# A change to a kernel

A Trainium2 kernel in Tile. Each change is traced through the code before it is run; then its result is given, and at the end why.

## The reference

~~~python
import math
import jax, jax.numpy as jnp
from jax import lax
import numpy as np
D_MODEL = 1024
BATCH = 1
SEQ = 256
DEPTH = 1
DEC_BATCH = 1
DEC_SEQ = 2048
PAST_LEN = 512
GRID_W = 64
N_HEADS = 4
HEAD_DIM = 64
V_DIM = 2 * HEAD_DIM
ATTN_WIDTH = N_HEADS * V_DIM
QK_WIDTH = N_HEADS * 2 * HEAD_DIM
N_FOUR_GROUPS = 4
FOUR_GROUP = 128
FOUR_WIDTH = N_FOUR_GROUPS * FOUR_GROUP
PROJ_WIDTH = 2 * QK_WIDTH + ATTN_WIDTH + FOUR_WIDTH
MIX_WIDTH = ATTN_WIDTH + FOUR_WIDTH
D_FF = 4 * D_MODEL
ROPE_BASE = 10000.0
ROPE_AXIS_DIM = HEAD_DIM // 2
Q_BLOCK = 128
EPS = 1e-6
kernel_name = "hybrid_diffattn_fnet_prefix_dit_step"
def rms_norm(x, g):
    xf = x.astype(jnp.float32)
    y = xf * lax.rsqrt(jnp.mean(xf * xf, axis=-1, keepdims=True) + EPS)
    return (y * g.astype(jnp.float32)).astype(x.dtype)
def adaln(cvec, w_mod, b_mod):
    m = jax.nn.silu(cvec) @ w_mod + b_mod
    return jnp.split(m[:, None, :], 6, axis=-1)
def rope_tables(n):
    rows = n // GRID_W
    row = jnp.broadcast_to(jnp.arange(rows)[:, None], (rows, GRID_W)).reshape(n).astype(jnp.float32)
    col = jnp.broadcast_to(jnp.arange(GRID_W)[None, :], (rows, GRID_W)).reshape(n).astype(jnp.float32)
    inv = ROPE_BASE ** (-jnp.arange(0, ROPE_AXIS_DIM, 2, dtype=jnp.float32) / ROPE_AXIS_DIM)
    ang_r = (row[:, None] * inv)[:, None, None, :]
    ang_c = (col[:, None] * inv)[:, None, None, :]
    return jnp.cos(ang_r), jnp.sin(ang_r), jnp.cos(ang_c), jnp.sin(ang_c)
def rotate_half_pairs(x, cos, sin):
    x1, x2 = jnp.split(x, 2, axis=-1)
    cos = cos.astype(x.dtype)
    sin = sin.astype(x.dtype)
    return jnp.concatenate([x1 * cos - x2 * sin, x2 * cos + x1 * sin], axis=-1)
def apply_axial_rope(x, tables):
    cos_r, sin_r, cos_c, sin_c = tables
    xr, xc = jnp.split(x, 2, axis=-1)
    return jnp.concatenate([rotate_half_pairs(xr, cos_r, sin_r), rotate_half_pairs(xc, cos_c, sin_c)], axis=-1)
def project(h, w_in, q_g, k_g):
    b, n, _ = h.shape
    p = h @ w_in
    q, k, v, f = jnp.split(p, [QK_WIDTH, 2 * QK_WIDTH, 2 * QK_WIDTH + ATTN_WIDTH], axis=-1)
    q = rms_norm(q.reshape(b, n, N_HEADS, 2, HEAD_DIM), q_g)
    k = rms_norm(k.reshape(b, n, N_HEADS, 2, HEAD_DIM), k_g)
    v = v.reshape(b, n, N_HEADS, V_DIM)
    f = f.reshape(b, n, N_FOUR_GROUPS, FOUR_GROUP)
    return q, k, v, f
def diff_lambda(lq1, lk1, lq2, lk2, lam_init):
    l1 = jnp.exp(jnp.sum(lq1.astype(jnp.float32) * lk1.astype(jnp.float32)))
    l2 = jnp.exp(jnp.sum(lq2.astype(jnp.float32) * lk2.astype(jnp.float32)))
    return l1 - l2 + lam_init
def diff_attention(q, k, v, lam):
    b, nq, h, _, dh = q.shape
    nblk = nq // Q_BLOCK
    scale = 1.0 / math.sqrt(dh)
    qb = q.reshape(b, nblk, Q_BLOCK, h, 2, dh).transpose(1, 0, 2, 3, 4, 5)
    def one_block(qblk):
        s = jnp.einsum('bqhmd,bkhmd->bhmqk', qblk, k).astype(jnp.float32) * scale
        p = jax.nn.softmax(s, axis=-1)
        a = p[:, :, 0] - lam * p[:, :, 1]
        return jnp.einsum('bhqk,bkhe->bqhe', a.astype(v.dtype), v)
    o = lax.map(one_block, qb)
    return o.transpose(1, 0, 2, 3, 4).reshape(b, nq, h, V_DIM)
def fourier_mix(f, w_four):
    b, n, _, _ = f.shape
    spec = jnp.fft.fft2(f.astype(jnp.float32), axes=(1, 3), norm='ortho').real.astype(f.dtype)
    return jnp.einsum('bngc,gce->bnge', spec, w_four).reshape(b, n, FOUR_WIDTH)
def merge(attn, four, subln_g, lam_init, w_out):
    b, n = attn.shape[:2]
    a = rms_norm(attn, subln_g) * (1.0 - lam_init)
    return jnp.concatenate([a.reshape(b, n, ATTN_WIDTH), four], axis=-1) @ w_out
def sq_relu_mlp(h, w1, w2):
    return jnp.square(jax.nn.relu(h @ w1)) @ w2
def setup_inputs(seed: int = 0) -> dict:
    key = jax.random.key(seed)
    ks = jax.random.split(key, 24)
    f32 = jnp.float32
    nrm = lambda k, shape, s: (jax.random.normal(k, shape, f32) * s)
    return {
        'x_prompt': nrm(ks[0], (BATCH, SEQ, D_MODEL), 1.0),
        'x_sample': nrm(ks[1], (DEC_BATCH, DEC_SEQ, D_MODEL), 1.0),
        'c': nrm(ks[2], (DEC_BATCH, D_MODEL), 1.0),
        'cache_k': nrm(ks[3], (DEC_BATCH, DEPTH, PAST_LEN, N_HEADS, 2, HEAD_DIM), 1.0),
        'cache_v': nrm(ks[4], (DEC_BATCH, DEPTH, PAST_LEN, N_HEADS, V_DIM), 1.0),
        'c_ctx': nrm(ks[5], (D_MODEL,), 1.0),
        'w_mod': nrm(ks[6], (DEPTH, D_MODEL, 6 * D_MODEL), 0.5 * D_MODEL ** -0.5),
        'b_mod': nrm(ks[7], (DEPTH, 6 * D_MODEL), 0.02),
        'norm1_g': 1.0 + nrm(ks[8], (DEPTH, D_MODEL), 0.02),
        'w_in': nrm(ks[9], (DEPTH, D_MODEL, PROJ_WIDTH), D_MODEL ** -0.5),
        'q_norm_g': 1.0 + nrm(ks[10], (DEPTH, HEAD_DIM), 0.02),
        'k_norm_g': 1.0 + nrm(ks[11], (DEPTH, HEAD_DIM), 0.02),
        'lambda_q1': nrm(ks[12], (DEPTH, HEAD_DIM), 0.1),
        'lambda_k1': nrm(ks[13], (DEPTH, HEAD_DIM), 0.1),
        'lambda_q2': nrm(ks[14], (DEPTH, HEAD_DIM), 0.1),
        'lambda_k2': nrm(ks[15], (DEPTH, HEAD_DIM), 0.1),
        'subln_g': 1.0 + nrm(ks[16], (DEPTH, V_DIM), 0.02),
        'w_four': nrm(ks[17], (DEPTH, N_FOUR_GROUPS, FOUR_GROUP, FOUR_GROUP), FOUR_GROUP ** -0.5),
        'w_out': nrm(ks[18], (DEPTH, MIX_WIDTH, D_MODEL), MIX_WIDTH ** -0.5),
        'norm2_g': 1.0 + nrm(ks[19], (DEPTH, D_MODEL), 0.02),
        'w1': nrm(ks[20], (DEPTH, D_MODEL, D_FF), D_MODEL ** -0.5),
        'w2': nrm(ks[21], (DEPTH, D_FF, D_MODEL), D_FF ** -0.5),
    }
def reference(x_prompt, x_sample, c, cache_k, cache_v, c_ctx, w_mod, b_mod, norm1_g, w_in,
              q_norm_g, k_norm_g, lambda_q1, lambda_k1, lambda_q2, lambda_k2, subln_g,
              w_four, w_out, norm2_g, w1, w2):
    xp = x_prompt
    xs = x_sample
    tables = rope_tables(xs.shape[1])
    new_k, new_v = [], []
    for l in range(DEPTH):
        lam_init = 0.8 - 0.6 * math.exp(-0.3 * l)
        lam = diff_lambda(lambda_q1[l], lambda_k1[l], lambda_q2[l], lambda_k2[l], lam_init)
        sh1, sc1, g1, sh2, sc2, g2 = adaln(c_ctx[None, :], w_mod[l], b_mod[l])
        h = rms_norm(xp, norm1_g[l]) * (1 + sc1) + sh1
        q, k, v, f = project(h, w_in[l], q_norm_g[l], k_norm_g[l])
        attn = diff_attention(q, k, v, lam)
        mix = merge(attn, fourier_mix(f, w_four[l]), subln_g[l], lam_init, w_out[l])
        xp = xp + g1 * mix
        h = rms_norm(xp, norm2_g[l]) * (1 + sc2) + sh2
        xp = xp + g2 * sq_relu_mlp(h, w1[l], w2[l])
        new_k.append(k)
        new_v.append(v)
        sh1, sc1, g1, sh2, sc2, g2 = adaln(c, w_mod[l], b_mod[l])
        h = rms_norm(xs, norm1_g[l]) * (1 + sc1) + sh1
        q, k, v, f = project(h, w_in[l], q_norm_g[l], k_norm_g[l])
        q = apply_axial_rope(q, tables)
        k = apply_axial_rope(k, tables)
        k_all = jnp.concatenate([cache_k[:, l].astype(k.dtype), k], axis=1)
        v_all = jnp.concatenate([cache_v[:, l].astype(v.dtype), v], axis=1)
        attn = diff_attention(q, k_all, v_all, lam)
        mix = merge(attn, fourier_mix(f, w_four[l]), subln_g[l], lam_init, w_out[l])
        xs = xs + g1 * mix
        h = rms_norm(xs, norm2_g[l]) * (1 + sc2) + sh2
        xs = xs + g2 * sq_relu_mlp(h, w1[l], w2[l])
    new_cache_k = jnp.stack(new_k, axis=1)
    new_cache_v = jnp.stack(new_v, axis=1)
    return (xp, xs, new_cache_k, new_cache_v)
_drawn_inputs = setup_inputs
def setup_inputs(seed=0):
    import zlib
    import numpy as np
    out = dict(_drawn_inputs(seed))
    spreads = {}
    factors = {'cache_k': 4.783,
     'cache_v': 4.024,
     'norm1_g': 3.117,
     'q_norm_g': 8.0,
     'k_norm_g': 2.759,
     'lambda_q1': 8.0,
     'lambda_k1': 3.667,
     'lambda_q2': 64.0,
     'lambda_k2': 8.0,
     'subln_g': 23.943,
     'norm2_g': 6.17}
    for name, (base, spread) in spreads.items():
        noise = np.random.default_rng([zlib.crc32(name.encode()), seed]).standard_normal(out[name].shape)
        drawn = base * np.exp(spread * noise) if base else spread * noise
        out[name] = __import__('jax').numpy.asarray(drawn.astype(out[name].dtype))
    for name, factor in factors.items():
        out[name] = (out[name] * factor).astype(out[name].dtype)
    return out
~~~

## The kernel

This version passes the check below. Parts that the changes do not touch are left out, as marked.

~~~python
import math
from contextlib import ExitStack
import numpy as np
import concourse.bass as bass
import concourse.tile as tile
from concourse import mybir
from concourse.masks import make_identity
F32 = mybir.dt.float32
F32R = mybir.dt.float32r
AF = mybir.ActivationFunctionType
ALU = mybir.AluOpType
AX = mybir.AxisListType
# ... lines 13 to 16 left out
KD = D // P
# ... lines 18 to 31 left out
def body(tc, a, out):
    nc = tc.nc
    ctx = ExitStack()
    with ctx:
# ... lines 36 to 66 left out
        nlam = cst("nlam", [P, 1])
# ... lines 68 to 98 left out
        def setup_gains(pool, lq):
# ... lines 100 to 107 left out
            nc.vector.tensor_reduce(ls, lq[:, 0:2, :], axis=AX.X, op=ALU.add)
            nc.scalar.activation(ls, ls, AF.Exp)
            nc.vector.tensor_sub(nlam, ls[:, 1:2], ls[:, 0:1])
            nc.vector.tensor_scalar_add(nlam, nlam, -LAM_INIT)
# ... lines 112 to 130 left out
        def mod_group_v(t2, pps, gi, w):
            pm = pps.tile([P, 4, 2], F32, tag="pm", name=f"pm{gi}")
            for s in range(2):
                acc = t2(f"macc{gi}_{s}")
                for k in range(KD):
# ... lines 136 to 138 left out
                    else:
                        nc.vector.scalar_tensor_tensor(acc, wk, sc, acc, op0=ALU.mult, op1=ALU.add)
# ... lines 141 to 153 left out
        def norm(pool, xt, nm, dst=None):
# ... lines 155 to 157 left out
            nc.vector.tensor_scalar(ss, ss, 1.0 / D, EPS, op0=ALU.mult, op1=ALU.add)
# ... lines 159 to 174 left out
        with ExitStack() as c1:
# ... lines 176 to 203 left out
            def squares(i, m, single=False):
# ... lines 205 to 209 left out
                nc.vector.tensor_reduce(ss[:, m * 8:m * 8 + 8], sq.rearrange("p (g d) -> p g d", d=64), axis=AX.X, op=ALU.add)
                c = slice(m * 8, m * 8 + 8) if single else slice(0, 16)
                if m == 1 or single:
                    nc.vector.tensor_scalar(ss[:, c], ss[:, c], 1.0 / 64, EPS, op0=ALU.mult, op1=ALU.add)
# ... lines 214 to 344 left out
            with tc.manual_schedule():
                with tc.tile_pool(name="p0r", bufs=3) as rows, tc.tile_pool(name="p0m", bufs=KD - 3, side="right") as more:
# ... lines 347 to 360 left out
                    for k in range(KD):
                        for gi in range(3):
                            nc.tensor.matmul(pr[gi][0:2, :], cols[:, k:k + 9:8], wm[k][:, gi * 512:gi * 512 + 512], start=(k == 0), stop=(k == KD - 1))
                        for s in range(2):
# ... lines 365 to 367 left out
                            else:
                                nc.vector.scalar_tensor_tensor(acc[s], wk, sc, acc[s], op0=ALU.mult, op1=ALU.add)
# ... lines 370 to 375 left out
                with tc.tile_pool(name="p0h", bufs=6, reuse_waits="tile") as halves:
# ... lines 377 to 399 left out
                    def h_mod(dst, pt, k, eng):
                        sc, sh = scale1[:, k, 1:2], modc[:, k, 1:2]
                        if eng is nc.vector:
                            nc.vector.tensor_scalar(dst, pt[:, k % 4, :], sc, sh, op0=ALU.mult, op1=ALU.add)
# ... lines 404 to 557 left out
        with ExitStack() as c2:
# ... lines 559 to 641 left out
            with tc.manual_schedule():
# ... lines 643 to 651 left out
                nc.gpsimd.tensor_scalar(kn[:, 0:1], ident[:, 0:1], -1.0, 0.0, op0=ALU.mult, op1=ALU.add)
# ... lines 653 to 658 left out
                def group_parts(h):
# ... lines 660 to 664 left out
                    nc.gpsimd.tensor_scalar(r[:, :, 2, :], f32(r[:, :, 1, :]), -1.0, 0.0, op0=ALU.mult, op1=ALU.add)
                    nc.gpsimd.tensor_scalar(l[:, :, 2, :], f32(l[:, :, 1, :]), -1.0, 0.0, op0=ALU.mult, op1=ALU.add)
# ... lines 667 to 722 left out
        with ExitStack() as c3_:
# ... lines 724 to 756 left out
            class Group:
# ... lines 758 to 810 left out
                def combine(self, j):
                    nk, tot = self.hd.nk, self.tot[j]
                    nc.vector.tensor_reduce(tot[:, 0:2], self.sm[j][:, :, 0:self.hd.nbk], axis=AX.X, op=ALU.add)
                    nc.vector.reciprocal(tot[:, 2:3], tot[:, 1:2])
                    (nc.vector if j and self.vcomb else nc.gpsimd).tensor_scalar(tot[:, 3:4], tot[:, 0:1], tot[:, 2:3], nlam, op0=ALU.mult, op1=ALU.mult)
                    nc.gpsimd.tensor_scalar(self.s0e[:, j:j + 1], tot[:, 0:1], tot[:, 0:1], EPS, op0=ALU.mult, op1=ALU.mult)
                    if j and self.vcomb:
                        return
                    for x in range(2):
# ... lines 820 to 824 left out
                        nc.gpsimd.tensor_scalar(p, p, tot[:, 3:4], 0.0, op0=ALU.mult, op1=ALU.add)
                        nc.gpsimd.tensor_add(d, d, p)
                def piece(self, b):
                    x = int(b * 512 >= PCUT)
                    d = self.p0[1][:, b * 512:b * 512 + 512]
                    nc.vector.scalar_tensor_tensor(d, self.p1[1, x][:, b * 512 - x * PCUT:b * 512 - x * PCUT + 512],
                                                   self.tot[1][:, 3:4], d, op0=ALU.mult, op1=ALU.add)
# ... lines 832 to 879 left out
                def o5(self):
                    nc.vector.scalar_tensor_tensor(self.oss[:, 0:2], self.oss[:, 0:2], 1.0 / P, self.s0e, op0=ALU.mult, op1=ALU.add)
                    pow_mhalf(self.oss[:, 2:4], self.oss[:, 0:2], 2)
                def o6(self):
                    for j in range(2):
                        c = slice(j * P, j * P + P)
                        nc.gpsimd.tensor_scalar(self.o[:, c], self.o[:, c], self.oss[:, 2 + j:3 + j], 0.0, op0=ALU.mult, op1=ALU.add)
                        (nc.gpsimd if self.end else nc.sync).dma_start(att[self.hd.tok0 + self.g * 2 + j][:, self.hd.hc], self.o[:, c])
            ev, GR = [], []
            def add(t, fn, *args):
# ... lines 890 to 908 left out
            for h in range(H):
                hd = Head(0, h)
                base = h * 32 * T
                add(base - 18 * T + 0.7 if h else -3.04 * T, hd.load_k)
                add(base - 14 * T + 0.7 if h else 0.9 * T, hd.load_v)
                for g in range(hd.ng):
                    gr = Group(hd, g)
                    GR.append(gr)
                    add(base - 3 * T if base else -3.03 * T, gr.qload)
                    for st in range(4):
                        j, m = divmod(st, 2)
                        t0 = base + st * T
                        for b in range(hd.nbk):
                            add(t0 + (SC["f"][m][b] - 1) * T, gr.fill, j, m, b)
                            add(t0 + (SC["r"][m][b] - 1) * T, gr.rowmax, j, m, b)
                            add(t0 + SC["e"][m][b] * T, gr.exp, j, m, b)
                        add(t0 + (CB[m] - 1) * T, gr.comb, j, m)
                        if m:
                            add(t0 + CC * T, gr.combine, j)
                    for n, kb in enumerate(range(0, hd.nkt, 2)):
                        w = base + (AVS + (0, 0, 1, 1, 1, 2, 2, 3, 3, 3)[n]) * T
                        add(w + PV["tr"][n] * T, gr.tr, kb)
                        add(w + PV["ah"][n] * T, gr.ah, kb)
                        if kb not in FULL:
                            add(w + PV["al"][n] * T, gr.al, kb)
                        add(w + PV["mu"][n] * T, gr.mul, kb)
                    w = base + (AVS + 5) * T
                    for n, fn in enumerate((gr.o1, gr.o2, gr.o3, gr.o4, gr.o5, gr.o6)):
                        if gr.last and n > 2:
                            LASTO.append(fn)
                        else:
                            add(w + (OT[1] + 0.05 if gr.last and n == 2 else OT[n]) * T, fn)
                    base += 4 * T
            add(base - 16 * T, load_wout)
# ... lines 943 to 1024 left out
        LEFT = {1: "a11", 2: "a12", 3: "s4", 4: "a22", 5: "s1", 6: "s2", 7: "s3"}
# ... lines 1026 to 1052 left out
        def w_ahead():
# ... lines 1054 to 1056 left out
            nc.vector.tensor_add(R["s1"], R["a21"], R["a22"])
            nc.vector.tensor_sub(R["s2"], R["s1"], R["a11"])
# ... lines 1059 to 1076 left out
        NTH = NT // P // 2
        seq = [i + s * NTH for i in (2, 3, 4, 5, 0, 1, 6, 7, 8) for s in range(2)]
        LAST = seq[-1]
        fss = cst("fss", [P, 4])
        with ExitStack() as c4, ExitStack() as c4x, ExitStack() as c4w:
# ... lines 1082 to 1093 left out
            def w_split(hf, k0=0, k1=KD):
                c = slice(hf * 512, hf * 512 + 512)
                wh, wl = WO[hf]
                for k in range(k0, k1):
                    nc.scalar.copy(wh[k], WOUT[k][:, c])
                    nc.vector.tensor_sub(wl[k], WOUT[k][:, c], f32(wh[k]))
            def x_load(i):
                src = a["x_prompt"][0][i * P:i * P + P] if i < 2 else a["x_sample"][0][i * P - NP:i * P - NP + P]
                if i == LAST:
                    XT[i] = [f32(ms2s.tile([P, 2, 384], F32R, tag="sh", name=f"xo{i}_{hf}", bufs=2)).rearrange("p a b -> p (a b)")[:, 0:512]
                             for hf in range(2)]
                    for hf in range(2):
                        nc.sync.dma_start(XT[i][hf], src[:, hf * 512:hf * 512 + 512])
                else:
                    XT[i] = tx.tile([P, D], F32, tag="x", name=f"xo{i}", bufs=3)
                    nc.sync.dma_start(XT[i], src)
            def mix_load(i):
                mT = tx.tile([P, 8, P], F32, tag="mT", name=f"mT{i}")
                nc.sync.dma_start(mT[:, 4:8, :], four[:, i * P:i * P + P].rearrange("(k p) t -> p k t", p=P))
                am = tx.tile([P, 512], F32, tag="am", name=f"am{i}")
                nc.sync.dma_start(am, att[i])
                M[i] = am, mT
            def mix(i, rest=False):
                am, mT = M[i]
                pm = pp.tile([P, 4, P], F32, tag="pm", name=f"pmx{i}", bufs=1)
                for k in range(4):
                    nc.tensor.transpose(pm[:, k, :], am[:, k * P:k * P + P], ident)
                nc.scalar.activation(mT[:, 0:4, :], pm, AF.Copy, scale=cols[:, 96:97])
                if rest:
                    m_split(i, 0)
                    return
                mh = tm.tile([P, KD, P], F32R, tag="mh", name=f"mh{i}")
                ml = tm.tile([P, KD, P], F32R, tag="ml", name=f"ml{i}")
                nc.vector.tensor_copy(mh, mT)
                nc.vector.tensor_sub(ml, mT, f32(mh))
                M[i] = mh, ml
            def m_split(i, k):
                mT = M[i][1]
                if i not in MS:
                    MS[i] = [tm.tile([P, KD, P], F32R, tag=f"m{x}", name=f"m{x}{i}") for x in "hl"]
                mh, ml = MS[i]
                nc.vector.tensor_copy(mh[:, k:k + 4, :], mT[:, k:k + 4, :])
                nc.vector.tensor_sub(ml[:, k:k + 4, :], mT[:, k:k + 4, :], f32(mh[:, k:k + 4, :]))
            def x_half(i, hf):
                return XT[i][hf] if i == LAST else XT[i][:, hf * 512:hf * 512 + 512]
            def out_mm(i, hf, ks=range(KD), first=True, last=True):
                mh, ml = MS.get(i) or M[i]
                if first:
                    PS[i, hf] = pp.tile([P, 512], F32, tag="po", name=f"po4_{i}_{hf}", bufs=3)
                po = PS[i, hf]
                wh, wl = WO[hf]
                for n, k in enumerate(ks):
                    mm3(po, mh[:, k, :], ml[:, k, :], wh[k], wl[k], first and not n, last and n == len(ks) - 1)
            def out_post(i, hf):
                s = 1 if i < 2 else 0
                gt = t4.tile([P, 512], F32, tag="gt", name=f"gt{i}_{hf}")
                nc.vector.tensor_mul(gt, PS.pop((i, hf)), g1[s][:, hf * 512:hf * 512 + 512])
                nc.vector.tensor_add(x_half(i, hf), x_half(i, hf), gt)
            def x_store(i):
                if i == LAST:
                    for hf in range(2):
                        nc.sync.dma_start(xnew[i][:, hf * 512:hf * 512 + 512], XT[i][hf])
                else:
                    nc.sync.dma_start(xnew[i], XT[i])
            def x_norm(i):
                XN[i] = tg.tile([P, D], F32, tag="xn", name=f"xn{i}")
                norm(t4, XT[i], f"b{i}", XN[i])
            def finish(i):
                s = 1 if i < 2 else 0
                HT[i] = mod_T(t4, pp, XN.pop(i), scale2, 24, s, f"b{i}", bufs=4)
                t = i % NTH
                b, c = t // 3, slice(t % 3 * P, t % 3 * P + P)
                if i < NTH:
                    if t == NTH - 1:
                        for p, k in ((1, 0), (2, 4)):
                            nc.sync.dma_start(hop[p][b][:, :, c], HT[i][:, k:k + 4, :])
                    return
                ha, hb = HT.pop(t), HT.pop(i)
                b11, b21, b12, b22 = ha[:, 0:4, :], ha[:, 4:8, :], hb[:, 0:4, :], hb[:, 4:8, :]
                T = [t4.tile([P, 4, P], F32, tag="ht", name=f"ht{n}_{t}", bufs=6) for n in range(4)]
                nc.gpsimd.tensor_sub(T[0], b12, b11)
                nc.gpsimd.tensor_sub(T[1], b22, T[0])
                nc.gpsimd.tensor_sub(T[2], b22, b12)
                nc.gpsimd.tensor_sub(T[3], T[1], b21)
                for p, src in ((1, b11), (6, T[1]), (2, b21), (7, T[2]), (5, T[0]), (4, T[3]), (3, b22)):
                    nc.sync.dma_start(hop[p][b][:, :, c], src)
            class Prompt:
                def __init__(self, h):
                    self.h, self.nm, self.p, self.S = h, f"p{h}", [None] * 2, [None] * 2
                def load(self):
                    h, nm = self.h, self.nm
                    kv = ms1.tile([P, 1536], F32R, tag="hr", name=f"kv{nm}", bufs=3)
                    self.K = [kv[:, m * 256:m * 256 + 256] for m in range(2)]
                    self.V = kv[:, 512:1024].rearrange("p (t x e) -> p t x e", t=2, x=2)
                    self.Q = [ms1.tile([P, 2, 256], F32R, tag="raw", name=f"q{nm}_{x}", bufs=8) for x in range(2)]
                    self.t = t4.tile([P, 26], F32, tag="pst", name=f"st{nm}")
                    for x in range(2):
                        nc.sync.dma_start(f32(self.Q[x]), qd[1][h, 0][:, x])
                    for m in range(2):
                        nc.sync.dma_start(f32(self.K[m]), kd[1][h, m])
                    nc.sync.dma_start(f32(self.V), vd[1][h])
                def bank(self, j):
                    return pp.tile([P, 512], F32, tag=("pr", "pg")[j], name=f"S{self.nm}_{j}", bufs=1)
                def scores(self):
                    for j in range(2):
                        S = self.S[j] = self.S[j] or self.bank(j)
                        for m in range(2):
                            for x in range(2):
                                nc.tensor.matmul(S[:, m * 256:m * 256 + 256], self.Q[x][:, m, j * P:j * P + P], self.K[m],
                                                 start=(x == 0), stop=(x == 1))
                def weights(self):
                    for j in range(2):
                        t = self.t[:, j * 10:j * 10 + 10]
                        S, p = self.S[j], ms2s.tile([P, 768], F32, tag="sl", name=f"pp{self.nm}_{j}", bufs=2)
                        self.p[j] = p
                        nc.vector.tensor_reduce(t[:, 0:2], S.rearrange("p (m k) -> p m k", m=2), axis=AX.X, op=ALU.max, negate=True)
                        for m in range(2):
# ... lines 1211 to 1224 stand in the diff
                    nc.scalar.copy(self.A[0], pt)
                    nc.vector.tensor_sub(self.A[1], pt, f32(self.A[0]))
                def mul(self):
                    po = pp.tile([P, 512], F32, tag="po", name=f"po{self.nm}", bufs=3)
                    for t in range(2):
                        c = slice(t * 256, t * 256 + 256)
                        mm3(po[:, 0:256], self.V[:, t, 0, :], self.V[:, t, 1, :], self.A[0][:, c], self.A[1][:, c], not t, bool(t))
                    self.o = ms2s.tile([P, 768], F32, tag="sh", name=f"o{self.nm}", bufs=2)
                    nc.scalar.copy(self.o[:, 0:256], po[:, 0:256])
                def out(self):
                    po, o, t = pp.tile([P, 512], F32, tag="pg", name=f"oo{self.nm}", bufs=1), self.o[:, 256:512], self.t
                    for j in range(2):
                        nc.tensor.transpose(po[:, j * P:j * P + P], self.o[:, j * P:j * P + P], ident)
                    nc.vector.tensor_copy(o, po[:, 0:256])
                    for j in range(2):
                        nc.scalar.activation(self.o[:, 512:512 + P], o[:, j * P:j * P + P], AF.Square, accum_out=t[:, 22 + j:23 + j])
                    nc.vector.scalar_tensor_tensor(t[:, 22:24], t[:, 22:24], 1.0 / P, t[:, 20:22], op0=ALU.mult, op1=ALU.add)
                    pow_mhalf(t[:, 24:26], t[:, 22:24], 2)
                    for j in range(2):
                        nc.gpsimd.tensor_scalar(o[:, j * P:j * P + P], o[:, j * P:j * P + P], t[:, 24 + j:25 + j], 0.0, op0=ALU.mult, op1=ALU.add)
                        nc.sync.dma_start(att[j][:, self.h * P:self.h * P + P], o[:, j * P:j * P + P])
            def prompt(slot):
                for h, gp in enumerate(PR):
                    k = slot - 2 - 2 * h
                    if k == 3:
                        gp.out()
                    elif k == 2:
                        gp.mul()
                    elif k == 1:
                        gp.tr()
                        if h < H - 2:
                            PR[h + 2].load()
                    elif k == 0:
                        gp.scores()
                        gp.weights()
            with tc.manual_schedule():
                N4 = len(seq)
                s0, s1, s2 = seq[:3]
                mix_load(s0)
                mix_load(s1)
                x_load(s0)
# ... lines 1266 to 1282 stand in the diff
                ms1 = ctx.enter_context(tc.tile_pool(name="m_s1", bufs=2, side="right"))
                ms2s = ctx.enter_context(tc.tile_pool(name="m_s2s", bufs=2, side="right", reuse_waits="tile"))
                mix_load(s2)
                x_load(s2)
                for h in range(2):
                    PR[h].load()
                out_mm(s1, 1)
                prompt(0)
                out_post(s0, 1)
                out_mm(s0, 0)
                prompt(1)
                mk_gate(pp, g1[0], 16, 0, (0,))
                out_post(s1, 1)
                mix(s2)
                out_post(s0, 0)
                x_store(s0)
                x_norm(s0)
                mix_load(seq[3])
                x_load(seq[3])
                out_mm(s1, 0)
                prompt(2)
                out_post(s1, 0)
                x_store(s1)
                x_norm(s1)
# ... lines 1307 to 1318 stand in the diff
                        c4w.close()
                        c4x.close()
                        ms2 = ctx.enter_context(tc.tile_pool(name="m_s2", bufs=2, side="right", reuse_waits="tile"))
                        c5r = ExitStack()
                        hpa = c5r.enter_context(tc.tile_pool(name="m_ha", bufs=1, side="right", reuse_waits="tile"))
                    out_post(i, 0)
# ... lines 1325 to 1332 stand in the diff
                    if n == N4 - 1:
                        mlp_ahead(2)
# ... lines 1335 to 1340 stand in the diff
                        h_load(0, ORDER[n - N4 + 6])
                    if n == N4 - 3:
                        w_ahead()
                        w_load(1)
        with c5r, ExitStack() as c5:
            hp.update((p, c5.enter_context(tc.tile_pool(name=f"m_h{p}", bufs=1, reuse_waits="tile"))) for p in (3, 4, 5, 2, 7))
            t5 = c5.enter_context(tc.tile_pool(name="m_t", bufs=2, reuse_waits="tile"))
            pp = c5.enter_context(tc.tile_pool(name="m_p", bufs=2, space=PSUM, reuse_waits="tile"))
            PSB, U, G = {}, {}, {}
            def w_add(q, n):
                R = RAW[q]
                x, y, f = (("a21", "a22", nc.vector.tensor_add), ("s1", "a11", nc.vector.tensor_sub),
                           ("a11", "a21", nc.vector.tensor_sub), ("a12", "s2", nc.vector.tensor_sub))[n]
                t = t5.tile([P, 512], F32, tag=f"ws{n}", name=f"ws{n}_{q}", bufs=1)
                f(t, R[x], R[y])
                R[f"s{n + 1}"] = t
            TS = {}
            def ts_load(k):
                TS[k] = ms1.tile([P, 4, 384], F32, tag="hr", name=f"ts{k}", bufs=3).rearrange("p a b -> p (a b)").rearrange("p (n c) -> p n c", n=3)
                nc.sync.dma_start(TS[k][:, 0:2, :], w2s[:, 0, k, :].rearrange("p (n c) -> p n c", n=2))
                nc.sync.dma_start(TS[k][:, 2, :], w2s[:, 1, k, 512:1024])
            def ts_sum(k):
                b = [TS[k][:, n, :] for n in range(3)]
                nc.vector.tensor_sub(b[0], b[1], b[0])
                nc.vector.tensor_sub(b[1], b[2], b[1])
                nc.vector.tensor_sub(b[2], b[2], b[0])
            def mms(q, p):
                b = q // NF
                bank = {1: "A", 2: "A", 6: "B", 7: "B", 5: "C", 3: "C", 4: "D"}[p]
                first = p in (1, 6, 5, 4)
                if first:
                    PSB[q, bank] = pp.tile([P, 384], F32, tag=f"p{bank}", name=f"p{bank}{q}")
                ps = PSB[q, bank]
                (wh, wl), (hh, hl) = WO5[wset(q), p], HO[b, p]
                for k in range(4):
                    c = slice(k * P, k * P + P)
                    nc.tensor.matmul(ps, wh[:, c], hh[:, k, :], start=first and k == 0, stop=False, skip_group_check=True)
                    nc.tensor.matmul(ps, wh[:, c], hl[:, k, :], start=False, stop=False, skip_group_check=True)
                    nc.tensor.matmul(ps, wl[:, c], hh[:, k, :], start=False, stop=k == 3, skip_group_check=True)
                return ps
            SQ = []
            def squares():
                for q, nm, z in SQ:
                    g = t5.tile([P, 384], F32, tag=f"g{nm}", name=f"g{nm}_{q}")
                    nc.scalar.activation(g, z, AF.Relu)
                    nc.scalar.activation(g, g, AF.Square)
                    G[q, nm] = g
                SQ.clear()
            def post(q, p, ps):
                def new(nm):
                    U[q, nm] = t5.tile([P, 384], F32, tag=f"u{nm}", name=f"u{nm}_{q}")
                    return U[q, nm]
                if p == 1:
                    nc.scalar.copy(new("s"), ps)
                elif p == 6:
                    nc.vector.tensor_add(new("2"), ps, U[q, "s"])
                elif p == 2:
                    SQ.append((q, "11", ps))
                elif p == 7:
                    nc.vector.tensor_add(new("3"), ps, U[q, "s"])
                else:
                    z = new("z")
                    if p == 4:
                        nc.vector.tensor_sub(z, U[q, "3"], ps)
                    else:
                        nc.vector.tensor_add(z, ps, U[q, "3" if p == 5 else "2"])
                    SQ.append((q, {5: "22", 4: "21", 3: "12"}[p], z))
            def g_add(q, n):
                g11, g12, g21, g22 = (G[q, x] for x in ("11", "12", "21", "22"))
                t = t5.tile([P, 384], F32, tag="gs", name=f"gs{n}_{q}", bufs=4)
                if n == 0:
                    nc.gpsimd.tensor_add(t, g12, g22)
                elif n == 1:
                    nc.gpsimd.tensor_sub(t, G[q, 0], g11)
                elif n == 2:
                    nc.gpsimd.tensor_sub(t, g11, g12)
                else:
                    nc.gpsimd.tensor_sub(t, g21, G[q, 1])
                G[q, n] = t
            def g_stores(q, n):
# ... lines 1421 to 1426 left out
            def fin_norm():
# ... lines 1428 to 1432 left out
                nc.vector.tensor_scalar(fss[:, 2:3], fss[:, 2:3], 1.0 / D, EPS, op0=ALU.mult, op1=ALU.add)
# ... lines 1434 to 1542 left out
        with ExitStack() as c6:
# ... lines 1544 to 1550 left out
            def x_load(i, b):
                for j in range(3):
                    tg = target(PO[i], 3 * b + j)
                    if tg:
                        X[j] = t6.tile([P, 512], F32, tag="x", name=f"x{i}_{b}_{j}", bufs=4)
                        nc.sync.dma_start(X[j], xnew[tg[0]][:, tg[1] * 512:tg[1] * 512 + 512])
# ... lines 1557 to 1597 left out
            with tc.manual_schedule():
                pend, NM, loaded, KS = None, 7 * 24, 4, []
                for i in range(7):
                    for b in range(3):
                        ps = [pp.tile([P, 512], F32, tag="ps", name=f"ps{i}_{b}_{j}", bufs=6) for j in range(3)]
                        for k in range(16):
# ... lines 1604 to 1618 left out
                            if k == 12 and (i, b) != (6, 2):
                                x_load(i, b)
                            if (i, b, k) == (6, 2, 6):
                                x_load(i, b)
# ... lines 1623 to 1703 left out
~~~

## The check

Each version is built for the chip and then run in the instruction-level simulator with its race detector on. The run must end, and the outputs must be finite and agree with the reference within bounds. A version can fail by a data race, a semaphore race, a deadlock, NaN or inf, wrong values, a read of memory that it has not written, or a refusal by the build. The simulator fills memory that was never written with NaN and refuses most reads of bytes that still belong to an earlier tile. Tile gives a tile its slot at its first write; tiles of one tag take their slots in the order in which the code first writes them, while other ready work may be reordered; a deadlock over slots is found when the kernel is built.

## Change 1, to the kernel above

~~~diff
--- before.py
+++ after.py
@@ -1211,14 +1211,13 @@
                             nc.scalar.activation(p[:, m * 256:m * 256 + 256], S[:, m * 256:m * 256 + 256], AF.Exp, bias=t[:, m:m + 1],
                                                  accum_out=t[:, 2 + m:3 + m])
                         nc.vector.reciprocal(t[:, 4:5], t[:, 3:4])
-                        nc.gpsimd.tensor_scalar(t[:, 5:6], t[:, 2:3], t[:, 4:5], nlam, op0=ALU.mult, op1=ALU.mult)
+                        nc.vector.tensor_scalar(t[:, 5:6], t[:, 2:3], t[:, 4:5], nlam, op0=ALU.mult, op1=ALU.mult)
+                        nc.vector.scalar_tensor_tensor(p[:, 0:256], p[:, 256:512], t[:, 5:6], p[:, 0:256], op0=ALU.mult, op1=ALU.add)
                         nc.gpsimd.tensor_scalar(self.t[:, 20 + j:21 + j], t[:, 2:3], t[:, 2:3], EPS, op0=ALU.mult, op1=ALU.mult)
-                        nc.gpsimd.tensor_scalar(p[:, 256:512], p[:, 256:512], t[:, 5:6], 0.0, op0=ALU.mult, op1=ALU.add)
-                        nc.gpsimd.tensor_add(p[:, 0:256], p[:, 0:256], p[:, 256:512])
                 def tr(self):
                     pt = pp.tile([P, 512], F32, tag="pr", name=f"pt{self.nm}", bufs=1)
-                    for t in range(2):
-                        for j in range(2):
+                    for j in range(2):
+                        for t in range(2):
                             c = (t * 2 + j) * P
                             nc.tensor.transpose(pt[:, c:c + P], self.p[j][:, t * P:t * P + P], ident)
                     self.A = [ms1.tile([P, 512], F32R, tag="raw", name=f"a{x}{self.nm}", bufs=8) for x in "hl"]
@@ -1266,17 +1265,17 @@
                 x_load(s1)
                 PR = [Prompt(h) for h in range(H)]
                 PR[0].S[0] = PR[0].bank(0)
+                w_split(1, 4, 7)
                 m_split(s0, 4)
-                w_split(1, 4, 6)
                 out_mm(s0, 1, (4, 5), True, False)
-                w_split(1, 6, 8)
+                w_split(1, 7, 8)
                 mix(s0, True)
                 out_mm(s0, 1, (6, 7), False, False)
                 w_split(1, 0, 4)
                 out_mm(s0, 1, range(4), False, True)
+                mix(s1)
                 for fn in LASTO:
                     fn()
-                mix(s1)
                 mk_gate(pp, g1[0], 16, 0, (1,))
                 w_split(0)
                 kv_even.close()
@@ -1307,12 +1306,11 @@
                 finish(s0)
                 for n, i in enumerate(seq[2:], 2):
                     out_mm(i, 0)
-                    prompt(2 * n - 1)
                     if n == 7:
                         mk_gate(pp, g1[1], 16, 1)
                     if n < N4 - 1:
                         mix(seq[n + 1])
-                    if n < N4 - 2:
+                    if n < N4 - 2 and n != N4 - 4:
                         mix_load(seq[n + 2])
                         x_load(seq[n + 2])
                     if n == N4 - 1:
@@ -1325,8 +1323,11 @@
                     if n == N4 - 1:
                         mlp_ahead(0)
                     finish(seq[n - 1])
+                    prompt(2 * n - 1)
+                    if n == N4 - 4:
+                        mix_load(seq[n + 2])
+                        x_load(seq[n + 2])
                     out_mm(i, 1)
-                    prompt(2 * n)
                     if n == N4 - 1:
                         mlp_ahead(1)
                     out_post(i, 1)
@@ -1335,6 +1336,7 @@
                     x_store(i)
                     if n < N4 - 1:
                         x_norm(i)
+                    prompt(2 * n)
                     if n == N4 - 7:
                         w_load(0)
                     if n in (N4 - 6, N4 - 5, N4 - 4):
~~~

### Trace

1. The diff, hunk by hunk.
   - `Prompt.weights`: the `t[:, 5:6]` product moves from gpsimd to vector. Two gpsimd instructions on `p` become one vector `scalar_tensor_tensor` that writes `p[:, 0:256]`.
   - `Prompt.tr`: the two loops swap. PSUM `pt` (tag `pr`) and its columns `c` are unchanged.
   - Start of the manual schedule: `w_split(1, 4, 7)` goes before `m_split(s0, 4)`, then `w_split(1, 7, 8)`. `mix(s1)` goes before the `LASTO` calls.
   - Main loop, first half: `prompt(2 * n - 1)` leaves its place before the loads. The loads skip `n == N4 - 4`.
   - Main loop, second half: `prompt(2 * n - 1)` now follows `finish(seq[n - 1])`, and the skipped loads come after it. `prompt(2 * n)` leaves its place after `out_mm(i, 1)`.
   - End of the iteration: `prompt(2 * n)` follows `x_norm(i)`.

2. `weights`. The old pair computed `p[:, 256:512] * t5`, then added it into `p[:, 0:256]`. The new line computes `(p[:, 256:512] * t5) + p[:, 0:256]`, the same value. `p` is `[P, 768]` F32 from `ms2s`, in SBUF, and `t` is a slice of `self.t`, also F32. The two pointer scalars `t[:, 4:5]` and `nlam` are both F32, so they share one dtype, as the Vector engine requires. The output has the same addresses and step as the second tensor input, so it is an exact in-place update. Is `p[:, 256:512]` needed scaled later? `tr` reads `self.p[j][:, t * P:t * P + P]` for t = 0, 1, columns 0 to 255 only. Nothing printed reads the scaled half.

3. Same-engine order in `weights`: `reciprocal` writes `t[:, 4:5]`, the next instruction reads it as a scalar and writes `t[:, 5:6]`, and the third reads that. The Trainium skill warns that the DRAIN does not make such a Vector read-after-write safe without a semaphore. Tile tracks RAW dependencies and generates the semaphores, and no critical section surrounds these lines. The remaining gpsimd line writes `self.t[:, 20 + j:21 + j]`, read in `out` as `t[:, 20:22]`; it still stands.

4. `tr`. The four (t, j) pairs still give c = 0, 128, 256, 384, each written once: order (0,0), (1,0), (0,1), (1,1) gives c = 0, 256, 128, 384. These transposes do not accumulate, so the order inside the bank has no effect on the values.

5. Start of the schedule. `out_mm(s0, 1, (4, 5), ...)` needs `wh[4]`, `wh[5]` and `m_split(s0, 4)`; both precede it. `(6, 7)` needs splits 6 and 7: 6 comes from `w_split(1, 4, 7)`, 7 from `w_split(1, 7, 8)`, both earlier. `range(4)` needs `w_split(1, 0, 4)` and the split from `mix(s0, True)`, both earlier. For `mix(s1)`, `am` and `mT` come from `mix_load(s1)`, which stays above. The bodies behind the `LASTO` entries are partly left out (`o3`, `o4`), so their tag interplay with `pm` cannot be fully traced; `o6` stores only to `att[self.hd.tok0 + ...]`.

6. The loop constants. From the reference, 256 + 2048 tokens give 18 tiles, so `NTH` is 9. The comprehension has 9 × 2 = 18 entries: seq = 2, 11, 3, 12, 4, 13, 5, 14, 0, 9, 1, 10, 6, 15, 7, 16, 8, 17. Hence `N4` = 18, and the excepted trip `N4 - 4` is n = 14, whose load is seq[16] = 8.

7. Prompt slots, with H = 4. `k = slot - 2 - 2 * h`, and `out` runs at k = 3, slot 5 + 2h: slots 5, 7, 9, 11 for heads 0 to 3. Slot 11 is `2 * n - 1` at n = 6. At n = 2 the slots are 3 and 4; at n = 5 they are 9 and 10. At n = 14 they are 27 and 28, where every k exceeds 3 and the calls do nothing.

8. Who reads what `out` writes? `out` stores `att[j][:, self.h * P:self.h * P + P]` for j = 0, 1. `mix_load(i)` reads all of `att[i]` with `nc.sync.dma_start(am, att[i])`. Tile 0 is seq[8], so it is loaded at n = 6; tile 1 is seq[10], loaded at n = 8.

9. Trip n = 6 before the change: `out_mm(5, 0)`, `prompt(11)` (head 3 stores columns 384 to 511 of `att[0]`), `mix(14)`, then `mix_load(0)`. The last store came just ahead of the read.

10. Trip n = 6 after: `out_mm(5, 0)`, `mix(14)`, then the guard `n < N4 - 2 and n != N4 - 4`, which is 6 < 16 and 6 != 14, so true. `mix_load(0)` is issued now. `prompt(11)` comes only after `finish(seq[5])`. Does the n = 14 exception cover this? No: it delays tile 8, which has no prompt attention in it.

11. Can Tile repair the order? It records dependencies from the program as traced. The read precedes the head-3 store in that program, so the tracked edge makes the store wait for the load. No edge can make the load wait for a store traced later. Heads 0 to 2 stored at slots 5, 7 and 9, n = 3, 4 and 5, so columns 0 to 383 are filled. Columns 384 to 511 of `att[0]` have no printed earlier writer: the group heads write through `hd.tok0`, whose value is left out, but tile 0 is a prompt tile (`x_load` takes `x_prompt` for i < 2). The simulator fills such memory with NaN.

12. Consequence. At n = 7, `mix(0)` transposes `am[:, 384:512]` through `pm`, the scaled copy puts it into `mT[:, 3, :]`, and `mh`, `ml` go into `out_mm(0, ...)`. If no check stopped the run first, NaN in one K block would poison every column of tile 0's projection, then `x_store(0)` and the prompt output. Tile 1 is safe: n = 8 comes after n = 6's `prompt(11)`.

13. Remaining moves, briefly. `mul` falls on even slots and takes a `po` slot (bufs=3); it now follows both `out_post` calls of its trip, so earlier banks have readers already issued. `tr` and `scores` share tag `pr` in the same relative order. `mk_gate(pp, g1[1], ...)` at n = 7 is after the last prompt work. The later loads for tile 8 at n = 14 still precede `mix(seq[16])` at n = 15.

14. Weighing. The early read of `att[0]` is certain on every schedule, since the order is fixed by the traced program and lies inside `manual_schedule`. An ordered read is not a data race, and no wait cycle appears. The stale part is memory never written, which surfaces as NaN; a direct report of an unwritten read is the nearest alternative, finite wrong values a lesser one. The forecast is a failure by NaN.

Verdict before the run: it produces NaN or inf (chance of passing: 4 in 100).

### Result

The version produced NaN or inf.

~~~text
NonfiniteError: att0_72 has 16384 nan elements, 25%
~~~

## Trying a fix

Step 10 found it. `att0_72` is `att[0]`; 16384 NaN are 128 by 128 of its 65536 elements, 25%: head 3's columns 384 to 511. `mix_load(0)` at n = 6 must follow `prompt(11)`; delaying that trip's loads keeps the moved prompt calls.

~~~diff
--- before.py
+++ after.py
@@ -1311,5 +1311,5 @@
                     if n < N4 - 1:
                         mix(seq[n + 1])
-                    if n < N4 - 2 and n != N4 - 4:
+                    if n < N4 - 2 and n not in (N4 - 12, N4 - 4):
                         mix_load(seq[n + 2])
                         x_load(seq[n + 2])
@@ -1325,5 +1325,5 @@
                     finish(seq[n - 1])
                     prompt(2 * n - 1)
-                    if n == N4 - 4:
+                    if n in (N4 - 12, N4 - 4):
                         mix_load(seq[n + 2])
                         x_load(seq[n + 2])
~~~

`N4 - 12` is 6, so tile 0's load is traced after head 3's store and Tile makes it wait. Tile 1 loads at n = 8, after every prompt store. The delayed tiles are first used at n = 7, and the order of loads within each tag is unchanged. What remains is a second fault behind the NaN, such as a slot wait in the left-out `o3` and `o4` or at n = 14; that seems less likely than a pass. Chance of passing: 85 in 100.

The patched version passed the check.

The pass confirms that holding tile 0's load until `prompt(11)` cures the fault; the patched version was not run on a chip. It gives up issuing that one trip's loads ahead of `finish(seq[n - 1])`. Calling `prompt(11)` above the loads at n = 6 would also trace that store before the load (not run).

"The delayed tiles are first used at n = 7" holds for tile 0 alone: tile 8 is first used at n = 15.

## Why change 1 failed

A dependency runs from the access traced first to the one traced later, so a load traced ahead of the store that fills its source cannot wait for it. Before the change `prompt(2 * n - 1)` stood right after `out_mm(i, 0)`, above the loads, and so kept store before load on every trip.

A chip would be harmed: by the code's order it too reads those columns before head 3's result is written, whatever DRAM then holds (not run).

The trace in hindsight. The forecast was right. Step 10 decided it. A detail of step 5 is false, without effect on the verdict: it counts `o3` among the `LASTO` entries, but `if gr.last and n > 2:` puts only `o4`, `o5` and `o6` there.

The figures of steps 6 to 9 hold on recount.

Step 11 rested on left-out lines for the absence of another writer of those columns and for `hd.tok0`; the message bears it out, since exactly one head's share was NaN. Step 5 left the body of `o4` untraced; the patched version keeps that reordering and passes.

To carry over. When a change moves a producer call past a load in an unrolled loop, compute from the index list which trips load what that producer writes, and check that on each of them every store the load needs is still traced before it.
